# A change to a kernel

A Trainium2 kernel in raw Bass. Each change is traced through the code before it is run; then its result is given, and at the end why.

## The inputs

From the reference program:

~~~python
D_MODEL = 1024
BATCH = 1
SEQ = 256
DEPTH = 1
N_META = 16
CHUNK = 128
PAD_FRONT = CHUNK - N_META
D_MIX = D_MODEL
RET_HEADS = 4
RET_DK = D_MIX // 2 // RET_HEADS
RET_DV = D_MIX // 2 // RET_HEADS
MLSTM_HEADS = 4
MLSTM_DH = D_MIX // 2 // MLSTM_HEADS
CONV_K = 5
N_EXPERTS = 16
EC_CAPACITY = 2
D_FF = 128 * ((8 * D_MODEL // 3 + 127) // 128)
ROPE_BASE = 10000.0
EPS = 1e-6
NEG = -1e30
RET_QK = RET_HEADS * RET_DK
RET_V = RET_HEADS * RET_DV
ML_W = MLSTM_HEADS * MLSTM_DH
N_GATES = 4 * MLSTM_HEADS
PROJ_SIZES = (RET_QK, RET_QK, RET_V, RET_V, ML_W, ML_W, ML_W, ML_W, N_GATES)
PROJ_COLS = sum(PROJ_SIZES)
SPLIT_AT = tuple(int(s) for s in np.cumsum(PROJ_SIZES)[:-1])
DEPTH_2 = 2
N_EVEN = (DEPTH_2 + 1) // 2
N_ODD = DEPTH_2 // 2
NEG_INF = -1e30
Q_BLOCK = 128
FOX_WIDTH = D_MODEL // 2
FOX_HEAD_DIM = 64
FOX_HEADS = FOX_WIDTH // FOX_HEAD_DIM
SC_WIDTH = D_MODEL - FOX_WIDTH
SC_GROUPS = SC_WIDTH // 64
SC_K = 3
LRU_WIDTH = D_MODEL
LRU_BW = 256
RG_CONV_K = 4
def setup_inputs(seed=0):
    out = dict(first_inputs(seed))
    for name, value in second_inputs(seed + 1).items():
        if name != "x":
            out[name + "_2"] = value
    return out
def setup_inputs(seed=0):
    import zlib
    import numpy as np
    out = dict(_drawn_inputs(seed))
    spreads = {}
    factors = {'conv_b': 4.062,
     'g_mix_post_2': 2.719,
     'g_cross_pre_2': 3.533,
     'g_cross_post_2': 3.046,
     'g_ffn_pre_2': 2.792,
     'g_ffn_post_2': 4.259,
     'c_conv_b_2': 4.679,
     'c_b_a_2': 60.135,
     'c_b_i_2': 23.503}
    for name, (base, spread) in spreads.items():
        noise = np.random.default_rng([zlib.crc32(name.encode()), seed]).standard_normal(out[name].shape)
        drawn = base * np.exp(spread * noise) if base else spread * noise
        out[name] = jnp.asarray(drawn.astype(out[name].dtype))
    for name, factor in factors.items():
        out[name] = (out[name] * factor).astype(out[name].dtype)
    return out
~~~

## The kernel

This version passes the check below. Parts that the changes do not touch are left out, as marked.

~~~python
from contextlib import ExitStack
import numpy as np
import concourse.bass as bass
from concourse import mybir
P = 128
F32 = mybir.dt.float32
F32R = mybir.dt.float32r
U32 = mybir.dt.uint32
ALU = mybir.AluOpType
ACT = mybir.ActivationFunctionType
AX = mybir.AxisListType
D = 1024
# ... lines 13 to 19 left out
EXP = 16
CAP = 2 * T // EXP
DFF = 2816
FT = DFF // P
# ... lines 24 to 27 left out
SLOTS = 11
SLOT = KT * 256
CSLOTS = 5
CSLOT = 2 * SLOT
ESLOTS = 8
DOWN_END = [-(-DFF * (g + 1) // D) for g in range(ESLOTS)]
DOWN_SLOT = [(D * (j + 1) - 1) // DFF for j in range(FT)]
# ... lines 35 to 43 left out
VEC_AT = {}
for _tile, _rows in enumerate(VEC_ROWS):
# ... lines 46 to 51 left out
VEC_COUNT = [sum(n for _, n in rows) for rows in VEC_ROWS]
# ... lines 53 to 94 left out
def build(nc, t, out):
    with ExitStack() as ctx:
# ... lines 97 to 102 left out
        def S(name):
            if name not in sems:
                sems[name] = ctx.enter_context(nc.semaphore(name))
            return sems[name]
        bank = [ctx.enter_context(nc.psum_tensor(f"bank{i}", [P, 512], F32)) for i in range(8)]
        W = sb("weight_ring", SLOTS * SLOT)
# ... lines 109 to 124 left out
        def vec_cols(name, n):
            tile, at, _ = VEC_AT[name]
            return VC[:, tile * P + at:tile * P + at + n]
        cursor = [0]
        def z(cols, at=None):
# ... lines 130 to 158 left out
        mvT, moT, rkT, rqT, rvT, rgT = (z(H * T) for _ in range(6))
        rk_rq = Z[:, cursor[0] - 4 * H * T:cursor[0] - 2 * H * T]
        mv, rv = z(TT * 512), z(TT * 512)
        xtok = Z[:, cursor[0] - 2 * TT * 512:cursor[0]]
        DEC = z(H * TT * T)
        dist_fwd, dist_bwd = z(256 + T), z(256 + T)
        dist_both = Z[:, cursor[0] - 2 * (256 + T):cursor[0]]
        bar_fwd, bar_bwd = z(T), z(384)
        cosT, sinT = z(T), z(T)
        pick = z(8 * P)
        z(P)
        into = z(64)
        rows = [z(T) for _ in range(7)]
        assert cursor[0] <= ARENA, cursor[0]
        vrow = QKP[:, 0:256]
        xnorm = tiles(DEC[:, 0:TT * D], TT)
        mix_high_a = rounded("mixer_high_a", "weight_ring", CSLOTS * CSLOT, 7 * T)
        mix_high_b = rounded("mixer_high_b", "arena", 24816, T)
        mix_low = rounded("mixer_low", "arena", 0, KT * T)
        gw_split = rounded("gate_weights_split", "arena", 12000, KT * P)
        gw_high = gw_split.rearrange("p (t s g c) -> p t s g c", t=KT, s=2, g=2)[:, :, 0, :, 0:8]
        gw_low = gw_split.rearrange("p (t s g c) -> p t s g c", t=KT, s=2, g=2)[:, :, 1, :, 0:8]
        gw_raw = GW[:].rearrange("p (t g c) -> p t g c", t=KT, g=2)
        def mix_high(i):
            return mix_high_a[:, T * i:T * i + T] if i < 7 else mix_high_b
        def qk_tile(i):
            return (i + H) % (2 * H)
        li, lf, Bf, Bb, rowt, sf, Mr = rows
        zrow = Mr
        floors = tiles(QKP[:, 0:8 * T], 8)
        head_denom, head_square = SQ[:, 1632:1632 + T], SQ[:, 1632 + T:1632 + 2 * T]
        ret_squares = QKP[:, 0:H * T]
        sines = [cosT, sinT]
        unit_rows = nc.dram_tensor("unit_rows", (16, T), F32).ap()
        def stabs(n):
            if n < 3:
                return pick[:, T * n:T * n + T]
            return dist_both[:, T * (n - 3):T * (n - 2)] if n < 6 else sines[n - 6]
        def hm_rstd(h):
            return pick[:, T * h:T * h + T] if h < 3 else dist_both[:, 0:T]
        ret_rstd = QK[:, H * T:2 * H * T]
        HM = mvT
        RET = rvT
        kT2 = z(2 * KT * 256, 0)
        v2 = z(2 * 2 * D, 4096)
        kvw = z(2 * 2 * D, 8192)
        mm = z(2 * KT * 256, 12288)
        mem_gains = VC[:, 192:208]
        utok = z(TT * D, 16384)
        counts = z(TT * 2 * EXP, 19456)
        token_rows = z(TT * EXP * 2, 19552)
        choice_tables = z(21280 - 19456, 19456)
        STe = z(TT * MPAD, 21088)
        xs = z(KT * MPAD, 21280)
        th = z(P * HF, 21808)
        hidT = z(P * HF, 23216)
        iota_row = z(T, 24624)
        aff = z(TT * EXP, 24896)
        u2 = z(KT * T, 19456)
# ... lines 218 to 223 stand in the diff
        memtok = z(2 * D, 12288)
        mT = z(KT * 256, 14336)
        o = 21808
        logitsT, affW, picked, running, vals = (z(n, o + T * i) for i, n in enumerate((T, T, T, T, 40)))
        ys = SQ[:, 0:512]
        Se = SQ[:, 512:768]
        xs_tok = SQ[:, 768:1280]
        htok = hT[:, 0:2 * D]
        x2 = z(2 * D, 8192)
        GAIN = z(2 * D, 10240)
        YG = z(2 * D, 12288)
        x_high = rounded("input_high", "arena", 14336, 2 * D)
        x_low = rounded("input_low", "arena", 16384, 2 * D)
        y_low = rounded("mixed_low", "arena", 18432, 2 * D)
        y_high = rounded("mixed_high", "weight_ring", CSLOTS * CSLOT, 2 * D)
        ring = rounded("weights_ring", "weight_ring", 0, CSLOTS * CSLOT)
        WORK = 20480
        fq, fk, fv, fb = (z(1024, WORK + 1024 * i) for i in range(4))
        fox_rows = rounded("fox_rows", "arena", WORK + 4096, 384)
        fc = hT[:, 0:1024]
        cu = hT[:, 1024:1024 + 4 * 258]
        fox_e = [SQ[:, 0:384], SQ[:, 384:768]]
        fox_pt = [SQ[:, 768:1152], SQ[:, 1152:1536]]
        frow, frow2, frow3 = YG[:, 0:256], YG[:, 256:512], YG[:, 512:768]
        fpick = YG[:, 768:1792]
        fox_pick = rounded("fox_pick_high", "arena", 12288 + 768, 1024)
        fox_bar = SQ[:, 1536:1920]
        f_high, f_low = y_high[:, 0:64], y_high[:, 64:128]
        lgate, lu = z(2048, WORK), z(2048, WORK + 2048)
        lup = hT[:, 0:8 * 259]
        ta, ti, lr = YG, z(2048, 0), z(2048, 4096)
        xq = z(2048, WORK)
        att_e = [z(512, WORK + 2048), z(512, WORK + 2560)]
        att_pt = [z(512, WORK + 3072), z(512, WORK + 3584)]
        hid_high_a = rounded("hidden_high_a", "arena", WORK, 4096)
        hid_high_b = rounded("hidden_high_b", "arena", 0, 1536)
        hid_low_b = rounded("hidden_low_b", "hT", 0, 1536)
        fth = [SQ[:, 1152:1664], SQ[:, 1664:2176]]
        def hidden_high(k):
            return hid_high_a[:, 512 * k:512 * k + 512] if k < 8 else hid_high_b[:, 512 * (k - 8):512 * (k - 8) + 512]
        def hidden_low(k):
            if k < 4:
                return y_high[:, 512 * k:512 * k + 512]
            if k < 8:
                return y_low[:, 512 * (k - 4):512 * (k - 4) + 512]
            return hid_low_b[:, 512 * (k - 8):512 * (k - 8) + 512]
        A_CHUNKS = [("w_in", c) for c in (8, 9, 10, 11, 12, 13, 0, 1, 2, 3, 4, 5, 14, 15, 6, 7)]
        A_CHUNKS += [("w_out", c) for c in range(4)]
        NA = len(A_CHUNKS)
        AB_OUT = (2, 3, 0, 1)
        C_CHUNKS = [("ab", c) for c in (4, 5, 0, 1, 2, 3, 6, 8, 10, 7, 9, 11)]
        C_CHUNKS += [("ab_out", c) for c in AB_OUT]
        for L in range(2):
            if L == 1:
                C_CHUNKS += [("c_in", c) for c in (4, 5, 6, 7)] + [("c_gates", 0)] + [("c_in", c) for c in (0, 1, 2, 3)]
                C_CHUNKS += [("c_out", c) for c in range(4)]
            C_CHUNKS += [(f"xq{L}", c) for c in range(4)] + [(f"xo{L}", c) for c in range(4)]
            for c in range(FT // 2):
                C_CHUNKS += [(f"gate{L}", c), (f"up{L}", c)]
# ... lines 283 to 294 stand in the diff
                self.taken = {"act": 0, "dve": 0}
                self.last = {}
            def add(self, bank_no, taker):
                before = self.last.get(bank_no)
                self.entries.append((bank_no, taker, before))
                self.taken[taker] += 1
                self.last[bank_no] = (taker, self.taken[taker])
                return len(self.entries) - 1
        pj = Projections()
        A_FIRST = [pj.add(k % 4 if k < 24 else k % 2, "act") for k in range(32)]
        A_OUT = [pj.add(k % 4, "dve") for k in range(8)]
        JUNCTIONS = 7
        ACC = [0, 0, 0, 4, 0, 0, 4]
        GAINS = [("final_norm_g", None, "g_mix_pre_2", 0), ("g_mix_post_2", 0, "g_cross_pre_2", 0),
                 ("g_cross_post_2", 0, "g_ffn_pre_2", 0), ("g_ffn_post_2", 0, "g_mix_pre_2", 1),
                 ("g_mix_post_2", 1, "g_cross_pre_2", 1), ("g_cross_post_2", 1, "g_ffn_pre_2", 1),
                 ("g_ffn_post_2", 1, None, None)]
        def acc_bank(j, t, half):
            return bank[ACC[j] + 2 * t + half]
        def feature_bank(j, t, half):
            return bank[4 - ACC[j] + 2 * t + half]
        C = {}
        def in_projections(keys, takers, j, banks=None):
            pj.last.clear()
            for n, (key, taker) in enumerate(zip(keys, takers)):
                C[key] = pj.add(banks[n] if banks else 4 - ACC[j] + n if j and n < 2 else n % 4, taker)
        for L in range(2):
            if L == 0:
                in_projections([("ab", c) for _, c in C_CHUNKS[0:12]], ["act"] * 8 + ["dve", "act", "act", "dve"], 0)
            else:
                in_projections([("c_in", c) for c in (4, 5, 6, 7)] + [("c_gates", k) for k in (0, 4, 1, 5, 2, 6, 3, 7)]
                               + [("c_in", c) for c in (0, 1, 2, 3)], ["act"] * 16, 3, [0, 1, 2, 3] * 3 + [4, 5, 6, 7])
            in_projections([("xq", L, c) for c in range(4)], ["act"] * 4, 1 + 3 * L)
            in_projections([(name, L, c) for c in range(FT // 2) for name in ("gate", "up")], ["dve"] * FT, 2 + 3 * L)
        OUT_ENDS = {("ab_out", AB_OUT[-1]): 1, ("xo0", 3): 2, ("down0", FT // 2 - 1): 3,
                    ("c_out", 3): 4, ("xo1", 3): 5, ("down1", FT // 2 - 1): 6}
        TURNED = [("xq0", 0), ("xq0", 1), ("gate0", 0), ("up0", 0), ("c_in", 4), ("c_in", 5),
                  ("xq1", 0), ("xq1", 1), ("gate1", 0), ("up1", 0)]
        chunk_used = []
        outs_used = 0
        for name, c in C_CHUNKS:
            L = int(name[-1]) if name[-1].isdigit() else None
            if (name, c) in TURNED:
                chunk_used.append((S("turn_ready"), TURNED.index((name, c)) + 1))
                continue
            if name in ("ab", "c_in"):
                entry = C[name, c]
            elif name == "c_gates":
                entry = C["c_gates", 7]
            elif name[:-1] in ("xq", "gate", "up"):
                entry = C[name[:-1], L, c]
            elif (name, c) in OUT_ENDS:
                chunk_used.append((S("acc_ready"), 4 * OUT_ENDS[name, c] + 4))
                continue
            else:
                outs_used += 1
                chunk_used.append((S("out_used"), outs_used))
                continue
            chunk_used.append((S("proj_ready"), entry + 1))
        split_chunks = [k for k, (name, c) in enumerate(C_CHUNKS) if name != "c_gates"]
        split_index = {k: n for n, k in enumerate(split_chunks)}
        def raw_slot(k):
            return W[:, (k % CSLOTS) * CSLOT:(k % CSLOTS) * CSLOT + SLOT]
        def second_half(k):
            return W[:, (k % CSLOTS) * CSLOT + SLOT:(k % CSLOTS + 1) * CSLOT]
# ... lines 360 to 363 left out
        def chunk_landed(eng, k):
            s = k % CSLOTS
            eng.wait_ge(landed(s), 16 * (A_USES[s] + B_USES[s] + k // CSLOTS + 1))
# ... lines 367 to 372 left out
        def proj_ready(eng, k):
            eng.wait_ge(S("proj_ready"), k + 1)
# ... lines 375 to 377 left out
        def vec_row_load(eng, tile, name, n):
# ... lines 379 to 382 left out
            eng.dma_start(vrow[at:at + n, tile * P:(tile + 1) * P], flat.rearrange("(r f) -> r f", f=P))\
# ... lines 384 to 390 left out
        block = ctx.enter_context(nc.Block())
        @block.sync
        def _(sp):
            x, meta = t["x"][0], t["meta_tokens"]
            xt = tiles(xtok, TT)
            sp.dma_start(xt[META:P, 0, :], x[0:P - META, :]).then_inc(S("tokens_landed"), 16)
            sp.dma_start(xt[0:META, 0, :], meta).then_inc(S("tokens_landed"), 16)
            sp.dma_start(xt[0:META, 2, :], x[2 * P - META:SEQ, :]).then_inc(S("x_landed"), 16)
            w_in = t["w_in"][0].rearrange("(t p) n -> p t n", p=P)
            w_out = t["w_out"][0].rearrange("(t p) n -> p t n", p=P)
            def stab_load(n):
                r = 4 * (n % 2) + n // 2
                sp.dma_start(stabs(n), unit_rows[r:r + 1].to_broadcast([P, T]))                  .then_inc(S("stab_landed" if n < 3 else "late_stab_landed"), 16)
            for k, (name, c) in enumerate(A_CHUNKS):
                if k >= CSLOTS:
                    sp.wait_ge(S("proj_ready"), 2 * (k - CSLOTS + 1))
                src = w_in if name == "w_in" else w_out
                sp.dma_start(tiles(raw_slot(k), KT), src[:, :, 256 * c:256 * c + 256]).then_inc(landed(k % CSLOTS), 16)
                if k == 0:
                    for name, n in VEC_ROWS[0][6:]:
                        vec_row_load(sp, 0, name, n)
                    for name, n in VEC_ROWS[1]:
                        vec_row_load(sp, 1, name, n)
                if k == 12:
                    sp.wait_ge(S("stab_ready"), 1)
                    sp.dma_start(unit_rows[0:8], sf[0:8]).then_inc(S("rows_stored"), 16)
                if k == 13:
                    sp.wait_ge(S("rows_stored"), 16)
                    for n in range(3):
                        stab_load(n)
                    sp.wait_ge(S("floor_ready"), 1)
                    sp.dma_start(unit_rows[8:16], Mr[0:8]).then_inc(S("rows_stored"), 16)
                if k == 14:
                    sp.wait_ge(S("rows_stored"), 32)
                    sp.dma_start(QKP[:, 0:8 * T], unit_rows[8:16].rearrange("(a r) n -> a (r n)", a=1).to_broadcast([P, 8 * T]))                      .then_inc(S("rows_stored"), 16)
                if k == 15:
                    sp.wait_ge(S("pool_mixer"), H * TT)
                    sp.wait_ge(S("rot_out"), 2 * H)
                    for n in range(3, 8):
                        stab_load(n)
            sp.dma_start(tiles(RW[:], KT), t["w_router"][0].rearrange("(t p) n -> p t n", p=P))\
              .then_inc(S("router_w_landed"), 16)
            sp.wait_ge(S("gates_ready"), 1)
            sp.dma_start(tiles(GW[:, 0:64], KT), t["ab_w_in_2"][0].rearrange("(t p) n -> p t n", p=P)[:, :, 1536:1544])\
              .then_inc(S("fox_w_landed"), 16)
            def expert_slot(s):
                return W[:, s * DFF:(s + 1) * DFF]
            mem = t["mem_2"][0].rearrange("(i p) n -> p i n", p=P)
            def last_a_use(s):
                lo, hi = s * DFF // CSLOT, ((s + 1) * DFF - 1) // CSLOT
                return max(max(k for k in range(NA) if k % CSLOTS == a) for a in range(lo, min(hi, CSLOTS - 1) + 1)) + 1
            def pair_slot(g):
                return W[:, 2 * g * DFF:2 * (g + 1) * DFF]
            def rows_of(name, e):
                return t[name][0][e:e + 1].rearrange("a (p t) n -> p (a t n)", p=P)
            def first_gate_load(s):
# ... lines 447 to 452 stand in the diff
                sp.dma_start(kvw[:], src[:, 4 * D * q:4 * D * (q + 1)]).then_inc(S("kv_landed"), 16)
# ... lines 454 to 460 stand in the diff
                mid = (ESLOTS - 1) * DFF
                sp.dma_start(W[:, 2 * g * DFF:mid], src[:, 2 * g * DFF:mid]).then_inc(landed(g), 16)
                sp.dma_start(W[:, mid:LAST_ROWS], src[:, mid:LAST_ROWS]).then_inc(landed(ESLOTS - 1), 16)
                sp.dma_start(W[:, LAST_ROWS:FT * D], src[:, LAST_ROWS:FT * D]).then_inc(S("apart_landed"), 16)
            def next_kv_load(e, stage):
                blocks = kv_blocks_through(e, stage)
                if blocks % 8 == 0 and (e, stage) in KV_STAGES and blocks < KV_BLOCKS:
                    sp.wait_ge(S("kv_used"), blocks)
# ... lines 469 to 481 stand in the diff
            def ahead_load(first, end):
                sp.dma_start(ahead[:, (first - AHEAD_SLOT) * DFF:(end - AHEAD_SLOT) * DFF], rows_of("w_up", 0)[:, first * DFF:end * DFF])\
                  .then_inc(S("apart_landed"), 16)
            sp.wait_ge(S("proj_ready"), 2 * last_a_use(0))
            first_gate_load(0)
            sp.wait_ge(S("y_ready"), 2 * H)
            sp.dma_start(tiles(memtok, 2), mem).then_inc(S("tokens_landed"), 16)
            ahead_load(AHEAD_SLOT + 1, ESLOTS)
            for s in range(1, ESLOTS):
                sp.wait_ge(S("proj_ready"), 2 * last_a_use(s))
                first_gate_load(s)
            sp.wait_ge(S("norm_sum"), 1)
            ahead_load(AHEAD_SLOT, AHEAD_SLOT + 1)
            for s in range(2):
                sp.wait_ge(S("gate_used"), s + 1)
                sp.dma_start(expert_slot(s), rows_of("w_up", 0)[:, s * DFF:(s + 1) * DFF])\
                  .then_inc(S("half_landed") if s else landed(0), 16)
            sp.wait_ge(S("gate_used"), 4)
            pair_load("w_up", 0, 1)
            for g in range(PAIRS - 2, PAIRS):
                sp.wait_ge(S("gate_used"), 2 * g + 2)
                pair_load("w_down", 0, g)
            for g in range(PAIRS - 2):
                sp.wait_ge(S("up_used"), 2 * g + 2)
                pair_load("w_down", 0, g)
# ... lines 507 to 515 stand in the diff
                if name == "ab":
                    at = 256 * c if c < 6 else 8 + 256 * c
                    return t["ab_w_in_2"][0].rearrange("(t p) n -> p t n", p=P)[:, :, at:at + 256]
                if name == "c_in":
                    return t["c_w_in_2"][0].rearrange("(t p) n -> p t n", p=P)[:, :, col]
                if name in ("ab_out", "c_out"):
                    src = {"ab_out": "ab_w_out_2", "c_out": "c_w_out_2"}[name]
                    return t[src][0].rearrange("(j p) n -> p j n", p=P)[:, 2 * c:2 * c + 2, :]
                if name == "c_gates":
                    return t["c_w_a_2"][0].rearrange("b (k p) n -> p (b k) n", p=P)
                L, name = int(name[-1]), name[:-1]
                if name == "xq":
                    return t["w_xq_2"][L].rearrange("(t p) n -> p t n", p=P)[:, :, col]
                if name == "xo":
                    return t["w_xo_2"][L].rearrange("(j p) n -> p j n", p=P)[:, 2 * c:2 * c + 2, :]
                gu_w = t["w_ffn_gu_2"][L].rearrange("(t p) n -> p t n", p=P)
                if name == "gate":
                    return gu_w[:, :, col]
                if name == "up":
                    return gu_w[:, :, DFF + 256 * c:DFF + 256 * c + 256]
                return t["w_ffn_down_2"][L].rearrange("(j p) n -> p j n", p=P)[:, 2 * c:2 * c + 2, :]
            def gains_load(j):
                post, post_at, pre, pre_at = GAINS[j]
                row = t[post] if post_at is None else t[post][post_at]
                sp.dma_start(GAIN[:, 0:D], row.rearrange("(a d) -> a d", a=1).to_broadcast([P, D])).then_inc(S("gains_landed"), 16)
                if pre is not None:
                    sp.dma_start(GAIN[:, D:2 * D], t[pre][pre_at].rearrange("(a d) -> a d", a=1).to_broadcast([P, D]))\
                      .then_inc(S("gains_landed"), 16)
            gains_after = {c_index["ab", 6]: 1, c_index["xo0", 0]: 2, c_index["gate0", 4]: 3, c_index["c_gates", 0]: 4,
                           c_index["xo1", 0]: 5, c_index["gate1", 4]: 6}
            for k, (name, c) in enumerate(C_CHUNKS):
                if k < CSLOTS:
                    g = min(g for g in range(ESLOTS) if DOWN_END[g] * D >= (k + 1) * CSLOT)
                    sp.wait_ge(S("down_used"), 8 * EXP - 8 + g + 1)
                else:
                    sp.wait_ge(*chunk_used[k - CSLOTS])
                src = chunk_source(name, c)
                sp.dma_start(tiles(raw_slot(k), src.shape[1]), src).then_inc(landed(k % CSLOTS), 16)
                if k == 0:
                    sp.wait_ge(S("kv_used"), KV_BLOCKS)
                    gains_load(0)
                if name == "c_gates":
                    sp.dma_start(tiles(second_half(k), KT), t["c_w_i_2"][0].rearrange("b (k p) n -> p (b k) n", p=P))\
                      .then_inc(S("router_w_landed"), 16)
                if k == CSLOTS:
                    sp.wait_ge(S("feat_ready"), 4)
                    sp.dma_start(fox_bar, t["fox_bar"]).then_inc(S("fox_tables"), 16)
                    sp.dma_start(fpick, t["fox_pick"]).then_inc(S("fox_tables"), 16)
                if k in gains_after:
                    j = gains_after[k]
                    sp.wait_ge(S("xn_ready"), 4 * j)
                    gains_load(j)
            y = out[0].rearrange("(i p) n -> p i n", p=P)
            for i in range(2):
                for half in range(2):
                    sp.wait_ge(S("x_ready"), 4 * (JUNCTIONS - 1) + 2 * i + half + 1)
                    sp.dma_start(y[:, i, 512 * half:512 * half + 512], x2[:, D * i + 512 * half:D * i + 512 * half + 512])\
# ... lines 573 to 575 left out
        def _(pool):
            pool.wait_ge(landed(0), 16)
# ... lines 578 to 640 left out
        def _(pe):
# ... lines 642 to 661 left out
            for j, n in enumerate(VEC_COUNT):
# ... lines 663 to 704 left out
            def project_a(first, last_chunk):
                for n in range(2 * first, 2 * last_chunk):
                    project_tile(n)
            def stream_transposes(first, count):
                xt = tiles(xtok, TT)
                for i in range(first, first + count):
# ... lines 711 to 721 left out
            for part, end in ((0, 104), (1, 40)):
                for i in range(KT):
                    last = pe.matmul(bank[4][0:end, 0:T], gw[:, i, 0:end], mix_low[:, T * i:T * i + T] if part else mix_high(i),
# ... lines 725 to 811 left out
            def ret_scores(h):
# ... lines 813 to 815 left out
                elif h == 1:
# ... lines 817 to 858 left out
            def out_part(n, first, end):
                k = 16 + n // 2
                if n % 2 == 0 and first == H:
                    weights_a(k)
                if first == H:
# ... lines 864 to 866 left out
                for part in range(3):
                    for i in range(first, end):
                        if n == 0 and part != 1:
                            pe.wait_ge(S("mix_high" if part == 0 else "mix_low"), MIX_HEADS + (i - H if i >= H else i + H) + 1)
                        last = pe.matmul(bank[pj.entries[A_OUT[n]][0]][:, 0:T], (high, low, high)[part][:, i, c],
                                         mix_low[:, T * i:T * i + T] if part == 2 else mix_high(i),
                                         start=(first == H and part == 0 and i == H),
                                         stop=(first == 0 and part == 2 and i == H - 1))
                if first == 0:
# ... lines 876 to 957 left out
            kw3 = tiles(kvw, 2)
            def gather():
                for j in range(TT):
                    gather_tile(j)
            def gather_tile(j):
                for half in range(2):
                    last = pe.matmul(bank[6][MPAD * half:MPAD * half + MPAD, :], ste3[:, j, :],
                                     ut3[:, j, 512 * half:512 * half + 512], start=(j == 0), stop=(j == TT - 1),
                                     skip_group_check=True)
                if j == TT - 1:
                    last.then_inc(S("rows_ready"), 1)
            def row_slots(e):
                tr = token_rows.rearrange("p (j a) -> p j a", j=TT)
                for half in range(2):
                    for j in range(TT):
                        last = pe.matmul(bank[2 if e else 6][MPAD * half:MPAD * half + MPAD, SLOT_COLS], ste3[:, j, :], tr[:, j, 2 * e:2 * e + 2],
                                         start=(j == 0), stop=(j == TT - 1), skip_group_check=True)
                if e == 0:
                    last.then_inc(S("hidT_ready"), 1)
            def kv_block(n):
                piece, values, c = n // 8, n // 4 % 2, n % 4
                m3 = tiles(mm[:, 2048 * (piece // 4):2048 * (piece // 4) + 2048], KT)
                if n % 8 == 0:
                    pe.wait_ge(S("kv_landed"), 16 * (piece + 1))
                if n == 0:
                    pe.wait_ge(S("norm_out"), 8 * 2)
                else:
                    pe.wait_ge(S("kv_taken"), n)
                at = D * values + 256 * c
                for a in range(2):
                    for i in range(2):
                        m = m3[:, 2 * (piece % 4) + i, :]
                        if values:
                            w, x = m[:, P * a:P * a + P], kw3[:, i, at:at + 256]
                        else:
                            w, x = kw3[:, i, at + P * a:at + P * a + P], m
                        last = pe.matmul(bank[7][:, 256 * a:256 * a + 256], w, x, start=(i == 0), stop=(i == 1))
                last.then_inc(S("kv_used"), 1)
            def rows_to_features():
                for i in range(4):
                    last = pe.transpose(bank[7][:, P * i:P * i + P], xs_tok[:, P * i:P * i + P], ident[:])
                last.then_inc(S("xs_ready"), 1)
            def hidden(e, first_bank, sem, use):
                for s in range(ESLOTS):
                    if use == 2 and s % 4 == 1 and e:
                        if s == 1:
                            pe.wait_ge(S("kv_taken"), kv_blocks_through(e, "gate"))
                        scatter(e, s // 4)
                    if use == 1 and s == 2 and e == 0:
                        pe.wait_ge(S("xs_taken"), 2)
                    w = W[:, s * DFF:(s + 1) * DFF]
                    if e == 0 and use == 1:
                        pe.wait_ge(landed(s), 16 * (A_USES[s] + 1))
                    elif e == 0 and s >= AHEAD_SLOT:
                        if s == AHEAD_SLOT:
                            pe.wait_ge(S("apart_landed"), 32)
# ... lines 1014 to 1021 stand in the diff
                            last = pe.matmul(bank[first_bank + c][MPAD * half:MPAD * half + MPAD, 0:(hi - lo) * HF],
                                             xs3[:, s, :], w[:, lo:hi, HF * half:HF * half + HF],
                                             start=(s == 0), stop=(s == ESLOTS - 1), skip_group_check=True)
                    last.then_inc(S(sem), 1)
                    if use == 1 and s % 2 == 0 and kv_blocks(e, "gate"):
                        kv_block(kv_blocks(e, "gate")[s // 2])
            def scatter(e, t, first_bank=6):
                if t == 0:
                    pe.wait_ge(S("y_taken"), e)
                    pe.wait_ge(S("se_ready"), e)
                elif first_bank == 6:
                    pe.wait_ge(S("scatter_taken"), 4 * e - 2)
                for half in range(2):
                    r = MPAD * half
                    pe.matmul(bank[first_bank + half][:], Se[r:r + MPAD, P * t:P * t + P], ys[r:r + MPAD, :],
                              start=True, stop=True).then_inc(S("scatter_ready"), 1)
            def gather_first():
                pe.wait_ge(S("utok_taken"), 6)
                for j in range(TT):
                    pe.wait_ge(S("ste_ready"), j + 1)
                    gather_tile(j)
            for n in range(4):
                pe.matmul(bank[7][:, 0:P], ones[:], ones[:], start=True, stop=True)
            gather_first()
            for b in range(2):
                pe.wait_ge(S("rows_taken"), b + 1)
                for i in range(2):
                    last = pe.transpose(bank[7 - 2 * b][:, P * i:P * i + P], xs_tok[:, P * (2 * b + i):P * (2 * b + i) + P], ident[:])
                last.then_inc(S("xs_ready"), 1)
            pe.wait_ge(S("utok_taken"), 14)
            hid3 = th.rearrange("p (f j) -> p f j", j=HF)
            for e in range(EXP):
                pe.wait_ge(S("xs_taken"), e + 2 if e else 1)
                hidden(e, 0, "gate_used", 1)
                if e == 0:
                    pe.wait_ge(S("pool_steps"), 6)
                    row_slots(0)
                    pe.matmul(bank[7][:, 0:256], ones[:], mem_squares[:, 0:256], start=True, stop=True).then_inc(S("norm_sum"), 1)
                hidden(e, 3, "up_used", 2)
                pe.wait_ge(S("scatter_taken"), 4 * e)
                if e + 1 < EXP:
                    pe.wait_ge(S("ste_ready"), TT * (e + 2))
                    gather()
                pe.wait_ge(S("hid_ready"), 3 * e + 3)
                for j in range(HF):
                    if j == 8 and e + 1 < EXP:
                        row_slots(e + 1)
                    last = pe.transpose(bank[j // 4][:, P * (j % 4):P * (j % 4) + P], hid3[:, :, j], ident[:])
                    if j % 4 == 3 or j == HF - 1:
                        last.then_inc(S("hidT_ready"), 1)
                if e + 1 < EXP:
                    pe.wait_ge(S("rows_taken"), e + 3)
                    if e == 0:
# ... lines 1075 to 1085 stand in the diff
                            pe.wait_ge(landed(DOWN_SLOT[j]), 32)
                        if DOWN_SLOT[j] == ESLOTS - 1:
                            pe.wait_ge(landed(ESLOTS - 1), 32)
                        if j == FT - 1:
                            pe.wait_ge(S("apart_landed"), 48)
                    at = P * (j % HF) + MPAD * (j // HF)
                    for half in range(2):
                        last = pe.matmul(bank[6][MPAD * half:MPAD * half + MPAD, :], hidT[:, at:at + MPAD],
                                         W[:, j * D + 512 * half:j * D + 512 * half + 512],
                                         start=(j == 0), stop=(j == FT - 1), skip_group_check=True)
                    if j + 1 in DOWN_END:
                        last.then_inc(S("down_used"), 1)
                    if j % 5 == 4 and kv_blocks(e, "down"):
                        if j == 4:
                            pe.wait_ge(S("xs_taken"), e + 3)
                        kv_block(kv_blocks(e, "down")[j // 5])
            for t in range(2):
                scatter(EXP, t, ACC[0] + 2 * t)
            for n in range(18):
                pe.matmul(bank[7][:, 0:P], ident[:], ident[:], start=True, stop=True)
            xh, xl = tiles(x_high, KT), tiles(x_low, KT)
            def to_features(j, t):
                for half in range(2):
                    pe.wait_ge(S("xn_ready"), 4 * j + 2 * t + half + 1)
                    for i in range(4):
                        at = D * t + 512 * half + P * i
                        last = pe.transpose(feature_bank(j, t, half)[:, P * i:P * i + P], YG[:, at:at + P], ident[:])
                    last.then_inc(S("feat_ready"), 1)
            def weights(key, kt, wait=True):
                k = c_index[key]
                n = split_index[k]
                if wait:
                    pe.wait_ge(S("weights_high"), NA + n + 1)
                    pe.wait_ge(S("weights_low"), NA + n + 1)
                return tiles(high_slot(k), kt), tiles(low_slot(k), kt)
            def three_passes(dst, parts, start, stop, check=False, inner=None, left_low=None, right_low=None):
                todo = [(wh, yh) for (wh, wl), (yh, yl) in parts] + [(wl, yh) for (wh, wl), (yh, yl) in parts] \
                    + [(wh, yl) for (wh, wl), (yh, yl) in parts]
                for n, (w, y) in enumerate(todo):
                    if left_low and n == len(parts):
                        pe.wait_ge(*left_low)
                    if right_low and n == 2 * len(parts):
                        pe.wait_ge(*right_low)
                    last = pe.matmul(dst, w, y, start=start and n == 0, stop=stop and n == len(todo) - 1, skip_group_check=check)
                    if n == 0 and inner is not None:
                        inner()
                return last
            def in_part(key, chunk, halves=(0, 1), inner=None):
                high, low = weights(chunk, KT, 0 in halves)
                entry = C[key]
                if 0 in halves:
                    pe_bank_free(pe, entry)
                for half in halves:
                    c = slice(P * half, P * half + P)
                    last = three_passes(bank[pj.entries[entry][0]][:, 256 * half:256 * half + 256],
                                        [((high[:, i, c], low[:, i, c]), (xh[:, i, :], xl[:, i, :])) for i in range(KT)], True, True, inner=inner)
                if 1 in halves:
# ... lines 1143 to 1171 left out
            def out_half(key, j, t, half, y, first=False, last=False, used=False, low_ready=None):
# ... lines 1173 to 1180 left out
                done = three_passes(acc_bank(j, t, half)[:], [((yh[:, jj, tok], yl[:, jj, tok]), (high[:, jj, c], low[:, jj, c]))
                                                              for jj in range(2)], first, last, True,
# ... lines 1183 to 1185 left out
                elif used:
# ... lines 1187 to 1203 left out
            for n, x in enumerate((xh, xl)):
# ... lines 1205 to 1211 left out
            def fox_scores(pair):
# ... lines 1213 to 1219 left out
                for n, (dst, r) in enumerate(heads):
# ... lines 1221 to 1279 left out
            out_pair(("ab_out", 2), 1, 0, mixed(2), first=True, low_ready=(S("value_low"), 1))
# ... lines 1281 to 1284 left out
            out_pair(("ab_out", 2), 1, 1, mixed(2), first=True, used=True)
# ... lines 1286 to 1294 left out
            def cross_attention(L):
# ... lines 1296 to 1357 left out
                out(0, 0, first=True)
                values(2)
                out(0, 1, first=True, used=True)
# ... lines 1361 to 1370 left out
            def ffn(L):
# ... lines 1372 to 1390 left out
                for c in range(n - 3):
                    out(c, 0, first=c == 0)
                    out(c, 1, first=c == 0, used=True)
# ... lines 1394 to 1431 left out
            for c, t in ((0, 0), (0, 1), (1, 0), (2, 0), (3, 0), (1, 1), (2, 1)):
                if t == 0:
                    pe.wait_ge(S("mixed_high"), 8 + c + 1)
                out_pair(("c_out", c), 4, t, mixed(c), first=c == 0, last=c == 3, used=t == 1, low_ready=(S("mixed_low"), 8 + c + 1))
# ... lines 1436 to 1441 left out
        def _(act):
# ... lines 1443 to 1460 left out
            def cast_a_to(end):
                while cast_a[0] < end:
                    k = cast_a[0]
                    act.wait_ge(landed(k % CSLOTS), 16 * (k // CSLOTS + 1))
# ... lines 1465 to 1524 left out
            def values(dst, first, count):
                d3 = tiles(dst, TT)
                for j in range(TT):
# ... lines 1528 to 1530 left out
                    act.activation(d3[0:ROWS[j], j, :], bank[first + j][0:ROWS[j], :], ACT.Copy).then_inc(S("values_taken"), 1)
            act.wait_ge(S("small_ready"), SMALL["pads"])
            mv_T, mo_T, rq_T, rk_T, rv_T, rg_T = (tiles(x, H) for x in (mvT, moT, rqT, rkT, rvT, rgT))
            for k in range(24):
                if k < 8:
                    take(k, qkp[:, k, PAD:PAD + T])
                elif k < 12:
# ... lines 1538 to 1622 left out
            def head_high(first):
                for n in range(first, first + H):
# ... lines 1625 to 1700 left out
            for e in range(EXP):
                exp_tanh_set()
                act.wait_ge(S("gate_used"), 8 * e + 8)
                for c, (lo, hi) in enumerate(HCHUNKS):
# ... lines 1705 to 1723 left out
                act.wait_ge(S("down_used"), 8 * e + 8)
# ... lines 1725 to 1779 left out
            def cast_weights_to(end):
                while casts[0] < len(split_chunks) and split_chunks[casts[0]] < end:
# ... lines 1782 to 1831 left out
            for n, c in enumerate((4, 5, 0, 1, 2, 3)):
# ... lines 1833 to 1848 left out
            for n in range(8):
# ... lines 1850 to 1864 left out
                elif n:
# ... lines 1866 to 1951 left out
            for k, c in enumerate((4, 5, 6, 7)):
# ... lines 1953 to 2017 left out
        def _(dve):
# ... lines 2019 to 2032 left out
            def split_a_to(end):
                while split_a[0] < end:
# ... lines 2035 to 2050 left out
            for j, n in enumerate(VEC_COUNT):
# ... lines 2052 to 2094 left out
            for i, chunks in enumerate((3, 4, 5, 5, 6, 6, 7, 8)):
# ... lines 2096 to 2306 left out
            for n, j in enumerate((2, 0, 1)):
# ... lines 2308 to 2350 left out
            for e in range(EXP):
                for n in kv_blocks(e, "gate"):
                    kv_add(n)
                for c, (lo, hi) in enumerate(HCHUNKS):
# ... lines 2355 to 2373 left out
                dve.wait_ge(S("up_used"), 8 * e + 8)
                dve.wait_ge(S("gu_ready"), 3 * e + 3)
                for c, (lo, hi) in enumerate(HCHUNKS):
# ... lines 2377 to 2382 left out
            def split_weights_to(end):
                while splits[0] < len(split_chunks) and split_chunks[splits[0]] < end:
# ... lines 2385 to 2490 left out
            dve.wait_ge(S("down_used"), 8 * EXP)
# ... lines 2492 to 2525 left out
            def att_normalise(n, spans):
# ... lines 2527 to 2529 left out
                for qi, v in enumerate(spans):
# ... lines 2531 to 2650 left out
            for k, c in enumerate((4, 5, 6, 7)):
# ... lines 2652 to 2722 left out
_INS = ["x", "meta_tokens", "mix_norm_g", "w_in", "b_gates", "conv_w", "conv_b", "ret_decay_logit", "ret_gn_g",
        "mlstm_gn_g", "w_out", "ffn_norm_g", "w_router", "w_gate", "w_up", "w_down", "final_norm_g", "mem_2",
# ... lines 2725 to 2741 left out
~~~

## The check

Each version is built for the chip and then run in the instruction-level simulator with its race detector on. The run must end, and the outputs must be finite and agree with the reference within bounds. A version can fail by a data race, a semaphore race, a deadlock, NaN or inf, wrong values, a read of memory that it has not written, or a refusal by the build. The simulator fills memory that was never written with NaN and refuses most reads of bytes that still belong to an earlier tile.

## Change 1, to the kernel above

~~~diff
--- before.py
+++ after.py
@@ -218,6 +218,8 @@
         rate_cols = stat[:, 6:9]
         SLOT_COLS = slice(384, 386)
         PAIRS = ESLOTS // 2
+        GROUPS = [(0, 3), (3, 6), (6, 8)]
+        GROUP_AT = {first: n for n, (first, _) in enumerate(GROUPS)}
         AHEAD_SLOT = ESLOTS // 2
         ahead = z((ESLOTS - AHEAD_SLOT) * DFF, 0)
         mem_squares = z(KT * 256, 12288)
@@ -283,12 +285,12 @@
             C_CHUNKS += [(f"down{L}", c) for c in range(FT // 2)]
         c_index = {key: k for k, key in enumerate(C_CHUNKS)}
         A_USES = [len([k for k in range(NA) if k % CSLOTS == s]) for s in range(SLOTS)]
-        B_USES = [(3 * EXP - (s >= PAIRS - 2) if s < PAIRS else 1) if s < ESLOTS else 0 for s in range(SLOTS)]
+        B_USES = [3 * EXP, 3 * EXP, 3 * EXP - 2, 3, 2] + [1 if s < ESLOTS else 0 for s in range(PAIRS + 1, SLOTS)]
         LAST_ROWS = (FT - 1) * D
         def landed(s):
             return S(f"ring_landed{s}")
         def pair_landed(eng, e, g, use):
-            eng.wait_ge(landed(g), 16 * (A_USES[g] + 3 * e + use - (g >= PAIRS - 2)))
+            eng.wait_ge(landed(g), 16 * (A_USES[g] + (3 * e + use - (g >= PAIRS - 2) if g < PAIRS - 1 else 2 + (e == EXP - 1))))
         class Projections:
             def __init__(self):
                 self.entries = []
@@ -447,6 +449,9 @@
                 sp.dma_start(expert_slot(s), rows_of("w_gate", 0)[:, s * DFF:(s + 1) * DFF]).then_inc(landed(s), 16)
             def pair_load(name, e, g):
                 sp.dma_start(pair_slot(g), rows_of(name, e)[:, 2 * g * DFF:2 * (g + 1) * DFF]).then_inc(landed(g), 16)
+            def group_load(name, e, n):
+                first, end = GROUPS[n]
+                sp.dma_start(W[:, first * DFF:end * DFF], rows_of(name, e)[:, first * DFF:end * DFF]).then_inc(landed(n), 16)
             def kv_load(piece):
                 L, q = piece // 4, piece % 4
                 src = t["w_xkv_2"][L:L + 1].rearrange("a (p t) n -> p (a t n)", p=P)
@@ -454,7 +459,7 @@
             def last_down_load():
                 src = rows_of("w_down", EXP - 1)
                 at = 2 * (PAIRS - 2) * DFF
-                sp.dma_start(W[:, at:at + DFF], src[:, at:at + DFF]).then_inc(landed(PAIRS - 2), 16)
+                sp.dma_start(W[:, at:at + DFF], src[:, at:at + DFF]).then_inc(landed(2 * (PAIRS - 2)), 16)
                 sp.dma_start(W[:, at + DFF:at + 2 * DFF], src[:, at + DFF:at + 2 * DFF]).then_inc(landed(2 * (PAIRS - 2) + 1), 16)
                 g = PAIRS - 1
                 sp.wait_ge(S("up_used"), 8 * EXP)
@@ -469,13 +474,18 @@
                     kv_load(blocks // 8)
             def rest_of_expert(e):
                 next_kv_load(e - 1, "down")
-                for g in range(PAIRS):
-                    sp.wait_ge(S("gate_used"), 8 * e + 2 * g + 2)
-                    pair_load("w_up", e, g)
+                for n, (_, end) in enumerate(GROUPS):
+                    sp.wait_ge(S("gate_used"), 8 * e + end)
+                    group_load("w_up", e, n)
                 next_kv_load(e, "gate")
+                if e < EXP - 1:
+                    for n, (_, end) in enumerate(GROUPS):
+                        sp.wait_ge(S("up_used"), 8 * e + end)
+                        group_load("w_down", e, n)
+                    return
                 for g in range(PAIRS):
                     sp.wait_ge(S("up_used"), 8 * e + 2 * g + 2)
-                    if e == EXP - 1 and g == PAIRS - 2:
+                    if g == PAIRS - 2:
                         last_down_load()
                         break
                     pair_load("w_down", e, g)
@@ -507,9 +517,9 @@
             sp.wait_ge(S("up_used"), ESLOTS)
             kv_load(0)
             for e in range(1, EXP):
-                for g in range(PAIRS):
-                    sp.wait_ge(S("down_used"), 8 * e - 8 + 2 * g + 2)
-                    pair_load("w_gate", e, g)
+                for n, (_, end) in enumerate(GROUPS):
+                    sp.wait_ge(S("down_used"), 8 * e - 8 + end)
+                    group_load("w_gate", e, n)
                 rest_of_expert(e)
             def chunk_source(name, c):
                 col = slice(256 * c, 256 * c + 256)
@@ -1014,8 +1024,10 @@
                         w = ahead[:, (s - AHEAD_SLOT) * DFF:(s - AHEAD_SLOT + 1) * DFF]
                     elif e == 0 and s == 1:
                         pe.wait_ge(S("half_landed"), 16)
-                    elif s % 2 == 0:
+                    elif e == 0 and s % 2 == 0:
                         pair_landed(pe, e, s // 2, use)
+                    elif e and s in GROUP_AT:
+                        pair_landed(pe, e, GROUP_AT[s], use)
                     w = w.rearrange("p (f j) -> p f j", j=FT)
                     for c, (lo, hi) in enumerate(HCHUNKS):
                         for half in range(2):
@@ -1075,11 +1087,15 @@
                         pe.wait_ge(S("norm_rstd"), 1)
                     rows_to_features()
                 pairs = 0
+                down_starts = [0, 2, 4, 6] if e in (0, EXP - 1) else [first for first, _ in GROUPS]
                 for j in range(FT):
                     if j < HF and j % 4 == 0:
                         pe.wait_ge(S("hidT_taken"), 3 * e + j // 4 + 1)
-                    while pairs <= DOWN_SLOT[j] // 2:
-                        pair_landed(pe, e, pairs, 3)
+                    while pairs < len(down_starts) and down_starts[pairs] <= DOWN_SLOT[j]:
+                        if e == EXP - 1 and pairs == PAIRS - 2:
+                            pe.wait_ge(landed(2 * pairs), 16 * (A_USES[2 * pairs] + 2))
+                        else:
+                            pair_landed(pe, e, pairs, 3)
                         pairs += 1
                     if e == EXP - 1:
                         if DOWN_SLOT[j] == 2 * (PAIRS - 2) + 1:
~~~

### Trace

1. Diff, in order.
- GROUPS [(0,3),(3,6),(6,8)] and GROUP_AT {0:0, 3:1, 6:2} are new Python tables.
- B_USES becomes [48, 48, 46, 3, 2, 1, 1, 1, 0, 0, 0].
- pair_landed gets a separate count for g = 3.
- group_load(name, e, n) writes W slots first..end and increments landed(n).
- last_down_load moves slot 4's increment from landed(2) to landed(4).
- rest_of_expert loads up by groups, and down by groups for e < 15; e = 15 keeps pairs.
- The gate loads of e ≥ 1 go by groups.
- PE hidden waits at s in 0, 3, 6 for e ≥ 1.
- PE down waits use down_starts, with a special wait on landed(4) at e = 15.

2. Does each landed semaphore receive what B_USES states? NA = 20 and CSLOTS = 5, so A_USES is 4 for s < 5 and 0 above.
- Expert 0: first_gate_load gives one unit of 16 to each of landed(0..7). Up gives landed(0) one (slot 1 goes to half_landed) and landed(1) one; up slots 4..7 go to apart_landed. Down gives landed(0..3) one each. The sums are 3, 3, 2, 2, 1, 1, 1, 1.
- Experts 1..14: gate, up and down give landed(0), (1), (2) three each, so 42.
- Expert 15: gate and up give two each to landed(0..2); down gives one to landed(0) and landed(1), then one each to landed(4), (5), (3), (7).
- Totals: 48, 48, 46, 3, 2. These match B_USES. Slots 5 and 7 reach 2 while B_USES says 1, but chunk_landed indexes only k % CSLOTS < 5, and the explicit PE waits on them ask 32 = 2 × 16.

3. Does pair_landed ask the right value? For e ≥ 1 and n = 0 or 1 it asks 4 + 3e + use. At e = 1 gate that is 8: four from A, three from expert 0, one now. For n = 2, the prior count is 4 + 2 + 3(e-1) = 4 + 3e - 1, and gate adds one, giving 4 + 3e; the formula gives 4 + 3e + 1 - 1. At e = 7, up: 4 + 21 + 2 - 1 = 26, and supply is 4 + 2 + 18 + 2 = 26. At e = 15, up: 4 + 45 + 2 - 1 = 50, supply 4 + 2 + 42 + 2 = 50. For g = 3, e = 0 asks 4 + 2 = 6 (gate, down) and e = 15 asks 7, both reached. Exact.

4. Expert 0 in `hidden`. Use 1 waits landed(s) per slot. Use 2: s = 0 asks landed(0) at 6, s = 1 half_landed, s = 2 landed(1) at 6 (gate slot 1, up pair 1), s = 3 is covered by pair 1, s ≥ 4 takes the ahead branch. `e == 0 and s % 2 == 0` keeps this, and `e and s in GROUP_AT` is not met.

5. Does PE read any slot not waited for at e ≥ 1? s = 0, 3, 6 wait for slots 0-2, 3-5, 6-7, and the others follow in order. Down: DOWN_SLOT[j] = (1024(j+1)-1)//2816 is the last slot row tile j touches. j = 8 ends at 9216, slot 3, so the start 3 is met and group 1 is waited for. j = 16 ends at 17408, slot 6, so group 2 is waited for. j = 21 is slot 7. Expert 0 uses [0,2,4,6] against its pair loads. No gap.

6. Do the new loads overwrite data still being read? Up group n waits `gate_used >= 8e + end`, and gate_used rises once per slot, so slots below end are read. Down likewise on up_used. Gate for e ≥ 1 waits `down_used >= 8e - 8 + end`. DOWN_END = 3, 6, 9, 11, 14, 17, 20, 22. end = 3 means j 0..8 done, 9216 ≥ 3·2816 = 8448. end = 6: j 0..16, 17408 ≥ 16896. end = 8: all 22. The increments ride on the PE matmul; the Trainium skill's PSUM page says engine-attached updates fire on completion, and its TensorE page says matmuls complete in program order. The freed spans are safe.

7. Could two DMAs in flight share one semaphore? The Trainium skill's DMA page warns that a shared count can then be met too early. For these expert loads it is enough that each new increment of landed(n) follows a PE wait on the previous one.
- Steady state: up group n is issued after PE used slots of gate group n, hence after that wait; down and next gate are the same.
- e = 0 to 1: gate group 1 on landed(1) is issued after down_used 6, that is j = 16; pair 1 was waited for at an earlier j. Gate group 0 overwrites slot 2, filled by pair 1; at down_used 3, j = 8 has DOWN_SLOT 3, so pair 1 is waited for. Gate group 1 overwrites slots 4, 5 of pair 2, waited for by j = 16. Gate group 2 comes after all 8.
- e = 15 down: pair 0 after up_used 122; group 0's up wait is past. Pair 1 (slots 2, 3, landed(1)) after up_used 124; slot 3 was used, so both group 0 and group 1 up DMAs were waited for.

8. last_down_load. It runs after up_used 126. Slot 4 goes to landed(4), last raised by expert 0's gate and waited for at 5 × 16; the new wait is 16·(4 + 2) = 96. Slot 5 on landed(5) is waited for at 32. After up_used 128, the slot 6 part raises landed(3) from 6 to 7 units and PE asks 7. landed(7) at 32, and apart_landed at 48, are untouched. Up group 2 on landed(2) was consumed at s = 6. Closed.

9. Hand-over to the second block. C chunk 2 adds to landed(2) after down_used 125; its last user was up group 2, waited for. Chunk 3 needs DOWN_END ≥ 16, g = 5, j 0..16; DOWN_SLOT[16] = 6 has met the landed(3) wait. Chunk 4 needs g = 6, and landed(4) was waited for at DOWN_SLOT 4. Chunks 0 and 1 follow the waits for pairs 0 and 1 (g = 1, j = 5; g = 2, j = 8). chunk_landed asks 4 + B_USES + 1 = 53, 53, 51, 8, 7, exact.

10. Can SP and PE block each other? SP for e: gate groups on down_used of e-1, then next_kv_load(e-1, "down"), whose blocks are issued at j = 4..19, before j = 21. Up groups need gate_used only. next_kv_load(e, "gate") waits for blocks issued during the gate pass, which needs no up or down load. Down groups need up_used only. PE gate s = 6 needs a load released at the end of the previous down. No cycle. The bodies of kv_add are left out but not altered.

11. Is a three-slot DMA legal? 8448 fp32 = 33792 bytes per partition, contiguous on both sides, 128 partitions, both tensors 22528 columns wide; group 2 ends at 22528 exactly, W having 11 × 2048 = 22528. Each row is below 64 KiB and descriptor counts are tiny.

12. The riskiest access is the e = 0 to 1 and e = 15 regrouping, where a group load covers slots filled under other semaphores. It is closed by the PE waits before the matmuls that raise down_used and up_used. Every count was exact and no fault was found; left-out lines could only hold another user of B_USES or landed. The forecast is that it passes.

Verdict before the run: it passes the check (chance of passing: 94 in 100).

### Result

The version passed the check. It also gave the right result on a Trainium2 chip.

## Why change 1 passed

A near version failed with a semaphore race:

~~~text
SemaphoreRace: SP (I-450) increments semaphore 109:ring_landed2 from 800 to 816 and is not ordered after PE (I-5674)'s wait for it >= 800, which can be met by SP (I-444) (incremented it to 800) and also by this update: on hardware the wait may pass after either.
~~~

From that version to this one:

~~~diff
--- before.py
+++ after.py
@@ -286,5 +286,5 @@
         c_index = {key: k for k, key in enumerate(C_CHUNKS)}
         A_USES = [len([k for k in range(NA) if k % CSLOTS == s]) for s in range(SLOTS)]
-        B_USES = [3 * EXP, 3 * EXP, 3 * EXP - 1, 3] + [1 if s < ESLOTS else 0 for s in range(PAIRS, SLOTS)]
+        B_USES = [3 * EXP, 3 * EXP, 3 * EXP - 2, 3, 2] + [1 if s < ESLOTS else 0 for s in range(PAIRS + 1, SLOTS)]
         LAST_ROWS = (FT - 1) * D
         def landed(s):
@@ -460,5 +460,5 @@
                 src = rows_of("w_down", EXP - 1)
                 at = 2 * (PAIRS - 2) * DFF
-                sp.dma_start(W[:, at:at + DFF], src[:, at:at + DFF]).then_inc(landed(PAIRS - 2), 16)
+                sp.dma_start(W[:, at:at + DFF], src[:, at:at + DFF]).then_inc(landed(2 * (PAIRS - 2)), 16)
                 sp.dma_start(W[:, at + DFF:at + 2 * DFF], src[:, at + DFF:at + 2 * DFF]).then_inc(landed(2 * (PAIRS - 2) + 1), 16)
                 g = PAIRS - 1
@@ -1093,5 +1093,8 @@
                         pe.wait_ge(S("hidT_taken"), 3 * e + j // 4 + 1)
                     while pairs < len(down_starts) and down_starts[pairs] <= DOWN_SLOT[j]:
-                        pair_landed(pe, e, pairs, 3)
+                        if e == EXP - 1 and pairs == PAIRS - 2:
+                            pe.wait_ge(landed(2 * pairs), 16 * (A_USES[2 * pairs] + 2))
+                        else:
+                            pair_landed(pe, e, pairs, 3)
                         pairs += 1
                     if e == EXP - 1:
~~~

The weakest place is the slot 4 load in `last_down_load`. At expert 15 SP issues it after `up_used` 8·15 + 2·2 + 2 = 126, which proves only that PE finished up slots 0 to 5.

Up group 2 (slots 6 and 7) raises `landed(2)` to 16·(4 + 46) = 800, and PE waits for 800 only at s = 6. That wait may still be pending at 126. The near version put slot 4's increment on the same semaphore, giving the message's 800 to 816, so the s = 6 wait could be met by either update. The count alone matches PE I-5674 to that wait.

Here the line `.then_inc(landed(2 * (PAIRS - 2)), 16)` uses `landed(4)`. Its last increment, expert 0's gate load, was waited for at 80; the new down wait asks 96. `B_USES` gives 46 and 2, so the later chunk waits fit.

Before the change `landed(2)` was safe for slot 4: pair 2 covered slots 4 and 5, and PE waited at s = 4, before `up_used` 126. The rule is that an increment must be ordered after a wait it could also meet, or after the increments that the wait counted, and the message reports the missing order after the wait; the DMA page supports it with stale data seen when two DMAs in flight share a semaphore.

The trace in hindsight. The forecast was right. Step 8 decided it with `landed(4)`: 80 already waited for, then 96. Step 8's "consumed at s = 6" is true of the final order but leaves out that this wait may be pending at `up_used` 126, which is why the move off `landed(2)` was needed; step 12 names the e = 15 regrouping but not this pending wait, which the waits it cites do not close. Step 10 rested on the left-out `kv_blocks`, `kv_blocks_through` and `kv_add`, and step 11 on the left-out `KT` and the left-out body of `sb`, which allocates `W`. The pass settles the doubt in step 10 about a cycle, and step 12's about another user of the semaphores, as far as this run reaches.

To carry over. When loads are regrouped so that waits move to a later slot, check for each increment whether the consumer's wait on that semaphore's previous value, or else every increment which that wait counts, precedes the event that releases the new load, above all in the last iteration that keeps the old grouping.
